# A change to a kernel

A Trainium2 kernel in raw Bass. Each change is traced through the code before it is run; then its result is given, and at the end why.

## The inputs

From the reference program:

~~~python
D_MODEL = 1024
BATCH = 1
SEQ = 256
DEPTH = 2
HY_WIDTH = 768
HY_EMB = 33
HY_FFN = 64
HY_FAST_DECAY_PCT = 0.3
HY_SLOW_DECAY_PCT = 1.5
HY_TARGET = 1e-2
HEAD_DIM = 64
ATT_GROUPS = ((128, 1), (512, 4), (2048, 16))
HEADS_PER_GROUP = 4
N_HEADS = HEADS_PER_GROUP * len(ATT_GROUPS)
ATT_WIDTH = N_HEADS * HEAD_DIM
ATT_OUT = HEADS_PER_GROUP * HEAD_DIM
ROPE_THETA = 10000.0
N_BRANCHES = 2
IN_SPLITS = (3 * HY_WIDTH, ATT_WIDTH, ATT_WIDTH, ATT_WIDTH, D_MODEL, D_MODEL)
IN_COLS = sum(IN_SPLITS)
N_EXPERTS = 16
N_GROUPS = 4
EXPERTS_PER_GROUP = N_EXPERTS // N_GROUPS
TOP_K = 2
D_EXPERT = 512
NORM_EPS = 1e-6
MASK_VALUE = -1e30
kernel_name = "hybrid_hyena_dilated_attn_grouped_moe_encoder"
_drawn_inputs = setup_inputs
def setup_inputs(seed: int = 0) -> dict:
    key = jax.random.key(seed)
    ks = iter(jax.random.split(key, 32))
    def nrm(shape, scale):
        return jax.random.normal(next(ks), shape, jnp.float32) * scale
    D, E, F = D_MODEL, N_EXPERTS, D_EXPERT
    C3 = 3 * HY_WIDTH
    return {
        "x": nrm((BATCH, SEQ, D), 1.0),
        "c": nrm((BATCH, D), 1.0),
        "norm1_g": 1.0 + nrm((DEPTH, D), 0.02),
        "norm2_g": 1.0 + nrm((DEPTH, D), 0.02),
        "w_ada": nrm((DEPTH, D, 6 * D), D ** -0.5),
        "b_ada": nrm((DEPTH, 6 * D), 0.02),
        "w_in": nrm((DEPTH, D, IN_COLS), D ** -0.5),
        "w_sc": nrm((DEPTH, 3, C3), 3 ** -0.5),
        "b_sc": nrm((DEPTH, C3), 0.02),
        "hf_w1": nrm((DEPTH, HY_EMB, HY_FFN), HY_EMB ** -0.5),
        "hf_b1": nrm((DEPTH, HY_FFN), 0.1),
        "hf_w2": nrm((DEPTH, HY_FFN, HY_FFN), HY_FFN ** -0.5),
        "hf_b2": nrm((DEPTH, HY_FFN), 0.1),
        "hf_w3": nrm((DEPTH, HY_FFN, HY_FFN), HY_FFN ** -0.5),
        "hf_b3": nrm((DEPTH, HY_FFN), 0.1),
        "hf_w4": nrm((DEPTH, HY_FFN, 2 * HY_WIDTH), 0.01),
        "hf_freq": 1.0 + nrm((DEPTH, HY_FFN), 0.01),
        "hy_bias": nrm((DEPTH, HY_WIDTH), 0.5),
        "w_br_h": nrm((DEPTH, HY_WIDTH, D), HY_WIDTH ** -0.5),
        "w_br_a": nrm((DEPTH, ATT_OUT, D), ATT_OUT ** -0.5),
        "w_out": nrm((DEPTH, D, D), D ** -0.5),
        "router_w": nrm((D, E), D ** -0.5),
        "router_bias": nrm((E,), 0.01),
        "moe_w1": nrm((DEPTH, E, D, F), D ** -0.5),
        "moe_w3": nrm((DEPTH, E, D, F), D ** -0.5),
        "moe_w2": nrm((DEPTH, E, F, D), F ** -0.5),
        "final_g": 1.0 + nrm((D,), 0.02),
    }
def setup_inputs(seed=0):
    import zlib
    import numpy as np
    out = dict(_drawn_inputs(seed))
    spreads = {}
    factors = {'hf_freq': 8.0, 'final_g': 2.796}
    for name, (base, spread) in spreads.items():
        noise = np.random.default_rng([zlib.crc32(name.encode()), seed]).standard_normal(out[name].shape)
        drawn = base * np.exp(spread * noise) if base else spread * noise
        out[name] = __import__('jax').numpy.asarray(drawn.astype(out[name].dtype))
    for name, factor in factors.items():
        out[name] = (out[name] * factor).astype(out[name].dtype)
    return out
~~~

## The kernel

This version passes the check below. Parts that the changes do not touch are left out, as marked.

~~~python
from collections import deque
from contextlib import ExitStack
import numpy as np
import concourse.bass as bass
from concourse import mybir
F32 = mybir.dt.float32
I32 = mybir.dt.int32
ALU = mybir.AluOpType
ACT = mybir.ActivationFunctionType
AX = mybir.AxisListType
P = 128
D = 1024
SEQ = 256
DEPTH = 2
NT = SEQ // P
ND = D // P
HY = 768
NH_CH = HY // P
NSC = 3 * NH_CH
EMB = 33
FFN = 64
HD = 64
HALF = HD // 2
GROUPS = 3
# ... lines 25 to 28 left out
DILATION = (1, 4, 16)
CLASSES = DILATION[1]
CLASS = SEQ // CLASSES
# ... lines 32 to 38 left out
NF = FE // P
# ... lines 40 to 49 left out
MOE = [(s, m, e) for s in range(STEPS) for m in range(3) for e in range(max(TILES[s]) + 1)]
# ... lines 51 to 71 stand in the diff
C_IOTA = C_TRI + P
# ... lines 73 to 82 left out
C_ALL = C_FOLD + NE
R_N1 = 0
R_WSC = R_N1 + ND
R_BSC = R_WSC + 3 * NSC
R_HYB = R_BSC + NSC
# ... lines 88 to 94 left out
TWOPI_LO = float(2.0 * np.pi - 6.28125)
PI_SAFE = 3.1415925
def constants():
    f64 = np.float64
# ... lines 99 to 116 stand in the diff
    tab[:, C_COS:C_COS + SEQ] = np.tile(np.cos(ang), (P // HALF, 1))
    tab[:, C_SIN:C_SIN + SEQ] = -np.tile(np.sin(ang), (P // HALF, 1))
    tab[:, C_SIN + SEQ:C_SIN + 2 * SEQ] = np.tile(np.sin(ang), (P // HALF, 1))
    row, j = np.arange(P) % CLASS, np.arange(CLASS)
    for t in range(NT):
# ... lines 122 to 124 left out
        near = (row[:, None] - j[None, :]) % (DILATION[2] // CLASSES) == 0
# ... lines 126 to 141 left out
    tab[:, C_UP:C_UP + EPG * EPG] = np.triu(np.ones((EPG, EPG)), 1).reshape(1, -1)
    tab[:, C_TWO:C_TWO + EPG] = TOP_K - 0.5 - np.arange(EPG)
    tab[:, C_ONCE:C_ONCE + EPG] = 0.5 - np.arange(EPG)
# ... lines 145 to 157 stand in the diff
            return ctx.enter_context(nc.sbuf_tensor(name, shape, dt))
        def sem(name):
            return ctx.enter_context(nc.semaphore(name))
        ring = [sb(f"ring{r}", [P, 8 * W]) for r in range(RING)]
        cst = sb("cst", [P, C_ALL])
        x = sb("x", [P, NT, D])
        xn = sb("xn", [P, NT, D])
        hT = sb("hT", [P, ND, SEQ])
        g2b = sb("g2b", [P, D])
        wide = sb("wide", [P, 5 * HY + 2 * NH_CH * SEQ + D + 2 * SEQ])
# ... lines 168 to 173 stand in the diff
        KX = hy[:, 4 * HY:5 * HY]
        x0T = hy[:, 5 * HY:5 * HY + NH_CH * SEQ].rearrange("p (c n) -> p c n", c=NH_CH)
        zvT = hy[:, 5 * HY + NH_CH * SEQ:5 * HY + 2 * NH_CH * SEQ].rearrange("p (c n) -> p c n", c=NH_CH)
        spare = hy[:, 5 * HY:5 * HY + 4 * W]
# ... lines 178 to 180 left out
        vrows = [sb(f"vrow{L}", [R_ALL, P]) for L in range(DEPTH)]
        brow = sb("brow", [DEPTH * 6 * ND, P])
        vTs = [sb(f"vT{L}", [P, R_ALL]) for L in range(DEPTH)]
        bT = sb("bT", [P, DEPTH, 6 * ND])
# ... lines 185 to 191 stand in the diff
        hw1 = sb("hw1", [EMB, DEPTH, FFN])
        hw2 = sb("hw2", [DEPTH * FFN, FFN])
        hw3 = sb("hw3", [DEPTH * FFN, FFN])
# ... lines 195 to 209 left out
        cut = [0]
        def region(size):
            a = area[:, cut[0]:cut[0] + size]
            cut[0] += size
            assert cut[0] <= AREA, cut[0]
# ... lines 215 to 223 stand in the diff
        acc_start = [region(W) for _ in range(2)]
        acc_main = [yatT[:, :, :].rearrange("p c n -> p (c n)"), acc_start[1]]
        cut[0] = 0
        qr = region(GROUPS * 2 * SEQ).rearrange("p (g x n) -> p g x n", g=GROUPS, x=2)
        kr = region(GROUPS * 2 * SEQ).rearrange("p (g x n) -> p g x n", g=GROUPS, x=2)
        v0 = region(NT * GW).rearrange("p (t n) -> p t n", t=NT)
# ... lines 230 to 235 stand in the diff
        ztok = xn[:, :, :].rearrange("p t d -> p (t d)")[:, 0:NT * HY].rearrange("p (t c) -> p t c", t=NT)
        sg = xn[:, :, :].rearrange("p t d -> p (t d)").rearrange("p (b t n) -> p b t n", b=2, t=NT)
        cut[0] = 0
# ... lines 239 to 241 left out
        cut[0] = 0
# ... lines 243 to 270 left out
        part = turned_in[:, ND * 32:].rearrange("p (t s) -> p t s", t=NT)
        better = [region(NT * NG * EPG * EPG).rearrange("p (a e f) -> p a e f", a=NT * NG, e=EPG) for _ in range(3)]
        ahead_g = [region(NT * NG * NG).rearrange("p (t g h) -> p t g h", t=NT, g=NG) for _ in range(3)]
        gscore, grank, chosen = [region(NT * NG).rearrange("p (t g) -> p t g", t=NT) for _ in range(3)]
        xT = hT[:, :, :].rearrange("p k n -> p (k n)").rearrange("p (t k s) -> p t k s", t=NT, k=ND)
        def row(i, tt):
# ... lines 277 to 283 stand in the diff
                return taps0[rows, b * HY + n * HW2:b * HY + (n + 1) * HW2]
            if b == 0:
                return g1b[rows, n * HW2:(n + 1) * HW2]
# ... lines 287 to 296 stand in the diff
        ones = cst[:, C_ONE:C_ONE + P]
        iota = cst[:, C_IOTA:C_IOTA + P]
        desc = cst[:, C_DESC:C_DESC + NE]
# ... lines 300 to 315 left out
        s_rest = sem("s_rest")
# ... lines 317 to 323 stand in the diff
        v_chain = sem("v_chain")
# ... lines 325 to 340 left out
        v_kt = sem("v_kt")
        p_ks = sem("p_ks")
        a_ks = sem("a_ks")
        v_kx = sem("v_kx")
# ... lines 345 to 347 left out
        v_hT = sem("v_hT")
# ... lines 349 to 354 stand in the diff
        a_v = sem("a_v")
# ... lines 356 to 450 left out
        def slot(L, kind, b, half=0):
# ... lines 452 to 454 left out
        for L, kind, b in blocks:
# ... lines 456 to 459 left out
        def released(L, kind, b, half):
# ... lines 461 to 477 left out
            if half == 0:
                return p_half, (L * STEPS + s) * 3 + m + 1
            return (p_up, (L * STEPS + s) * 2 + 1 + m) if m < 2 else (p_down, (L * STEPS + s + 1) * 2)
# ... lines 481 to 490 stand in the diff
            return range(4 * spot, 4 * spot + 4) if L + 1 < DEPTH and s == SPECTRA_STEP else ()
        def nyquist_in(L, s):
            return L + 1 < DEPTH and s == SPECTRA_STEP + 1
        def filter_bank(L, n):
            return bank[(5, 4 if L else 7)[n]]
# ... lines 496 to 500 left out
        def _(sp):
            sp.dma_start(zpos[0:EMB, :], t["zpos"]).then_inc(s_mlp, 16)
            sp.dma_start(hw1[:, :, :], t["hf_w1"].rearrange("l k n -> k l n")).then_inc(s_mlp, 16)
            for n, name in ((0, "hf_b1"), (3, "hf_freq")):
                sp.dma_start(hrow[n:n + 1, :], t[name].rearrange("(a l) n -> a (l n)", a=1)).then_inc(s_mlp, 16)
            for L, kind, b, half in loads:
# ... lines 507 to 524 left out
                elif kind == "moe":
# ... lines 526 to 532 left out
                    name, order = ("moe_w1", "moe_w3", "moe_w2")[m], "(k p) f -> p k f" if m == 2 else "(p k) f -> p k f"
                    part = slice(half * (NF if m == 2 else ND) // 2, (half + 1) * (NF if m == 2 else ND) // 2)
                    sp.dma_start(dst.rearrange("p (k f) -> p k f", f=D if m == 2 else FE)[:, part, :],
                                 t[name][L, experts[e], :, :].rearrange(order, p=P)[:, part, :]).then_inc(landing, 16)
# ... lines 537 to 541 left out
        @block.gpsimd
# ... lines 543 to 550 stand in the diff
                pool.dma_start(vrow[R_N1:R_WSC, :], t["norm1_g"][L, :].rearrange("(k p) -> k p", p=P)).then_inc(s_small, 16)
                pool.dma_start(vrow[R_WSC:R_BSC, :], t["w_sc"][L, :, :].rearrange("j (k p) -> (j k) p", p=P))\
                    .then_inc(s_small, 16)
                pool.dma_start(vrow[R_BSC:R_HYB, :], t["b_sc"][L, :].rearrange("(k p) -> k p", p=P)).then_inc(s_small, 16)
                pool.dma_start(vrow[R_HYB:R_ALL, :], t["hy_bias"][L, :].rearrange("(k p) -> k p", p=P)).then_inc(s_small, 16)
# ... lines 556 to 558 left out
            for L in range(DEPTH):
                if L == 0:
                    _, landing, value = slot(0, "in", 0)
                    pool.wait_ge(landing, value)
                    pool.dma_start(cst[:, C_IC:C_ALL], t["cst"][:, C_IC:C_ALL]).then_inc(s_rest, 16)
# ... lines 564 to 571 left out
                                   .to_broadcast([P, D])).then_inc(s_gbias, 16)
# ... lines 573 to 585 stand in the diff
            pool.wait_ge(s_out, 16 * NT)
        @block.tensor
        def _(pe):
            def mm(dst, lhsT, rhs, start, stop):
                return pe.matmul(dst, lhsT, rhs, start=start, stop=stop, skip_group_check=True)
            for L in range(DEPTH):
# ... lines 592 to 597 left out
                def ada_post(n, l=L):
                    pe.wait_ge(v_ada, l * N_ADA + n + 1)
                    part = acc(l, n)
                    if n // 2 in (2, 5):
                        q = (n // 2 == 5) * 2 + n % 2
# ... lines 603 to 609 stand in the diff
                        for k in range(ND):
                            last = mm(bank[6][half, (n // 2) * ND + k:(n // 2) * ND + k + 1], part[:, k::ND],
# ... lines 612 to 627 left out
                def transposes_to_h():
                    pe.wait_ge(v_xn, L + 1)
                    for k in range(ND):
                        for tt in range(NT):
                            last = pe.transpose(bank[k // 2][:, (k % 2) * SEQ + tt * P:(k % 2) * SEQ + (tt + 1) * P],
                                                xn[:, tt, k * P:(k + 1) * P], ident)
                        if k % 2:
                            last.then_inc(p_tr, 1)
# ... lines 636 to 670 stand in the diff
                    pe.wait_ge(s_mlp23, 16 * 2)
                    for s, w in ((1, hw2), (2, hw3)):
                        pe.wait_ge(a_fh, s)
# ... lines 674 to 680 stand in the diff
                    pe.wait_ge(v_c, 2)
# ... lines 682 to 687 left out
                    pe.transpose(bank[6][:, DEPTH * P:DEPTH * P + DEPTH * 6 * ND], brow[:, :],
                                 ident[0:DEPTH * 6 * ND, 0:DEPTH * 6 * ND]).then_inc(p_vec, 1)
                    pe.wait_ge(v_vec, 4)
                    ada_post(0)
                    ada_post(1)
# ... lines 693 to 702 stand in the diff
                    transposes_to_h()
                for c in range(NSC):
                    w = block_of("in", c // 4)
                    if c >= 4:
                        pe.wait_ge(v_u, L * NSC + c - 3)
                    for k in range(ND):
                        if c == 0 and k % 2 == 0:
                            pe.wait_ge(v_hT, L * 4 + k // 2 + 1)
                        last = mm(bank[c % 4][:, 0:SEQ], w[:, k, (c % 4) * P:(c % 4 + 1) * P], hT[:, k, :],
                                  k == 0, k == ND - 1)
# ... lines 713 to 720 stand in the diff
                    col = NSC * P + g * GW
# ... lines 722 to 725 left out
                    for xx in range(2):
                        for k in range(ND):
                            for hh in range(HPG):
                                a = o + hh * HD + xx * HALF
                                last = mm(bank[4 + g % 2][hh * HALF:(hh + 1) * HALF, xx * SEQ:(xx + 1) * SEQ],
                                          w[:, k, a:a + HALF], hT[:, k, :], k == 0, k == ND - 1)
# ... lines 732 to 744 stand in the diff
                    if u == 0:
                        pe.wait_ge(a_zt, (L + 1) * 4)
# ... lines 747 to 767 stand in the diff
# ... lines 768 to 787 left out
                pe.wait_ge(v_y, (L + 1) * NH_CH)
                mm(bank[1][:, 0:NE], ones, shift_sum, True, True).then_inc(p_sh, 1)
# ... lines 790 to 805 left out
                def scores(tt):
                    if tt:
                        pe.wait_ge(v_s, L * NT + tt)
                    for xx in range(2):
                        for hh in range(HPG):
                            rows = slice(hh * HALF, (hh + 1) * HALF)
                            mm(bank[hh][:, 0:SEQ], qr[rows, 0, xx, tt * P:(tt + 1) * P], kr[rows, 0, xx, :],
                               xx == 0, xx == 1)
                    for c in range(2):
                        part = slice((2 * tt + c) * CLASS, (2 * tt + c + 1) * CLASS)
                        for g in (1, 2):
                            for xx in range(2):
                                for hh in range(HPG):
                                    rows = slice(hh * HALF, (hh + 1) * HALF)
# ... lines 820 to 830 left out
                def values(u):
                    tt, hh = u // HPG, u % HPG
                    pe.wait_ge(a_pt, L * UNITS + u + 1)
                    rows, cols = slice(hh % 2 * HD, hh % 2 * HD + HD), slice(hh * HD, (hh + 1) * HD)
# ... lines 835 to 938 left out
                mm(bank[5][:, NE:2 * NE], ones, rb[oh][:, 0, :], False, True).then_inc(p_pos, 1)
                mm(bank[6][:, 0:NE], ones, rb[oh][:, 0, :], True, False)
                mm(bank[6][:, 0:NE], ones, rb[oh][:, 1, :], False, True).then_inc(p_cnt, 1)
# ... lines 942 to 995 left out
                def scatter(s):
# ... lines 997 to 999 left out
                    for tt in range(NT):
                        for h in range(2):
                            if tt == 0:
                                pe.wait_ge(v_yS, n * 2 + h + 1)
# ... lines 1004 to 1026 stand in the diff
                    if s:
# ... lines 1028 to 1042 left out
                with pe.If(over > 0):
# ... lines 1044 to 1049 left out
                    with pe.Fori(0, NE * TURNS) as i:
# ... lines 1051 to 1058 left out
                        for which in range(2):
                            for half in range(2):
                                pe.wait_ge(X["x_in"], i * 96 + 16 * (2 * which + half + 1))
# ... lines 1062 to 1071 left out
                        for half in range(2):
                            pe.wait_ge(X["x_in"], i * 96 + 16 * (5 + half))
# ... lines 1074 to 1087 left out
        def _(sc):
            sc.dma_start(cst[:, 0:C_CT], t["cst"][:, 0:C_CT]).then_inc(s_id, 16)
# ... lines 1090 to 1094 left out
            sc.dma_start(cst[:, C_CT:C_IC], t["cst"][:, C_CT:C_IC]).then_inc(s_tab, 16)
            sc.wait_ge(p_c, 1)
            sc.activation(stat[:, 0, 0:ND], bank[0][:, 0:ND], ACT.Sigmoid).then_inc(a_c, 1)
            for L in range(DEPTH):
                vT = vTs[L]
                def squares():
# ... lines 1101 to 1104 left out
                    sc.wait_ge(a_chain, L * 4 + 1)
# ... lines 1106 to 1112 stand in the diff
                if L == 0:
                    for s in range(3):
                        sc.wait_ge(v_fu, s + 1)
# ... lines 1116 to 1123 stand in the diff
                    sc.wait_ge(p_u, L * NSC + c + 1)
                    if c >= 2 * NH_CH + 1:
                        sc.wait_ge(v_u, L * NSC + c)
                    dst = x0T[:, c, :] if c < NH_CH else zvT[:, c - NH_CH, :] if c < 2 * NH_CH else tmp[:, 0:SEQ]
                    sc.activation(dst, bank[c % 4][:, 0:SEQ], ACT.Identity,
                                  bias=vT[:, R_BSC + c:R_BSC + c + 1],
                                  scale=vT[:, R_WSC + NSC + c:R_WSC + NSC + c + 1]).then_inc(a_u, 1)
                    for u in spectra_after(L, c):
                        spectrum_kept(u, L)
                for tt in range(NT):
                    for half in range(2):
                        sc.wait_ge(p_zt, L * 4 + 2 * tt + half + 1)
                        sc.activation(ztok[:, tt, half * HW2:(half + 1) * HW2],
                                      bank[tt * 2 + half][:, 0:HW2], ACT.Copy).then_inc(a_zt, 1)
# ... lines 1138 to 1188 left out
                def keep_part(tt):
                    sc.wait_ge(p_part, L * NT + tt + 1)
                    sc.activation(part[:, tt, :], bank[tt][:, 0:P], ACT.Copy).then_inc(a_part, 1)
# ... lines 1192 to 1282 left out
        def _(dv):
# ... lines 1284 to 1292 left out
            def link(ins):
                count[0] += 1
                ins.then_inc(v_chain, 1)
                dv.wait_ge(v_chain, count[0])
            for L in range(DEPTH):
                vT = vTs[L]
# ... lines 1299 to 1303 left out
                def ada_part(n, k, l=L, kind="ada"):
                    w, landing, value = slot(L, kind, n)
                    part, c = acc(l, n), cpad[:, k, 0:1]
# ... lines 1307 to 1314 left out
                    else:
                        dv.scalar_tensor_tensor(part, wk, c, part, ALU.mult, ALU.add).then_inc(v_ada, 1)
# ... lines 1317 to 1319 left out
                def ada_gate(n):
                    if n // 2 in (2, 5):
                        g = g1b if n // 2 == 2 else g2b
                        cols = slice((n % 2) * W, (n % 2 + 1) * W)
                        dv.wait_ge(s_gbias, (L + 1) * 32)
                        dv.wait_ge(p_mod, L * N_ADA + n + 1)
                        dv.tensor_tensor(g[:, cols], bank[7][:, :], g[:, cols], ALU.add).then_inc(v_mod, 1)
# ... lines 1327 to 1339 left out
                def angle(s):
# ... lines 1341 to 1347 stand in the diff
                    link(dv.scalar_tensor_tensor(fu, fk, -TWOPI_LO, fu, ALU.mult, ALU.add))
                    dv.tensor_scalar(fu, fu, PI_SAFE, -PI_SAFE, ALU.min, ALU.max).then_inc(v_fu, 1)
                def shift_and_scale(l):
                    dv.wait_ge(p_mod, l * N_ADA + N_EARLY)
                    cols = slice(0, 2 * ND)
                    link(dv.tensor_tensor(modT[:, cols], bank[0 if l else 6][:, cols], bT[:, l, cols], ALU.add))
                    dv.scalar_tensor_tensor(A1[:, :], modT[:, ND:2 * ND], 1.0, vTs[l][:, R_N1:R_N1 + ND],
# ... lines 1355 to 1385 stand in the diff
                    dv.tensor_copy(hvT[:, :], bank[4][:, 0:4]).then_inc(v_vec, 1)
# ... lines 1387 to 1403 left out
                                   bank[6][:, DEPTH * P:DEPTH * P + DEPTH * 6 * ND]).then_inc(v_vec, 1)
# ... lines 1405 to 1411 stand in the diff
                    norm(L * 2 + 1).then_inc(v_xn, 1)
                to_h()
                for c in range(NSC):
                    dv.wait_ge(a_u, L * NSC + c + 1)
# ... lines 1416 to 1422 left out
                    if c >= 2 * NH_CH:
                        link(last)
# ... lines 1425 to 1430 stand in the diff
                        ada_parts(4, 2 * (c - 2), 2 * (c - 2) + 2)
                    if c in (9, 13):
                        ada_gate(4 + (c - 9) // 4)
                def second_shift_and_scale():
                    dv.wait_ge(p_mod, L * N_ADA + 10)
                    cols = slice(3 * ND, 5 * ND)
# ... lines 1437 to 1463 left out
                def conv_product(u):
                    m, n = u // 2, u % 2
                    if u == 0:
                        dv.wait_ge(v_kx, (L + 1) * 2)
# ... lines 1468 to 1470 left out
                    cols = slice(n * HW2, (n + 1) * HW2)
# ... lines 1472 to 1475 left out
                    dv.tensor_tensor(ct[2], zr, Ks[:, m, cols], ALU.mult)
                    link(dv.tensor_tensor(ct[3], zs, kx, ALU.mult))
                    dv.tensor_tensor(Kr[:, m, cols], ct[0], ct[1], ALU.subtract)
# ... lines 1479 to 1486 stand in the diff
                    for hh in range(HPG):
# ... lines 1488 to 1494 left out
                    dv.tensor_scalar(stat[:, 2, part], stat[:, 0, part], -SCALE, None, ALU.mult).then_inc(v_s, 1)
# ... lines 1496 to 1501 left out
                dv.wait_ge(v_u, (L + 1) * NSC)
# ... lines 1503 to 1535 left out
                for q in range(4):
# ... lines 1537 to 1542 left out
                    for tt in range(NT):
                        dv.wait_ge(a_gate, L * 8 + 2 * q + tt + 1)
                        dv.wait_ge(p_br, L * 8 + 2 * q + tt + 1)
                        cols = slice((q % 2) * W, (q % 2 + 1) * W)
# ... lines 1547 to 1549 left out
                        else:
                            link(dv.tensor_tensor(mtmp, bank[2 + tt][:, :], sg[:, q % 2, tt, :], ALU.mult))
                            dv.tensor_tensor(merged[:, tt, cols], merged[:, tt, cols], mtmp, ALU.add).then_inc(v_br, 1)
                            dv.wait_ge(v_br, L * 8 + 2 * q + tt + 1)
                def add_to_x(n, tt):
                    dv.wait_ge(p_wo, L * 4 + 2 * n + tt + 1)
                    cols = slice(n * W, (n + 1) * W)
                    link(dv.tensor_tensor(mtmp, bank[2 * n + tt][:, :], g1b[:, cols], ALU.mult))
                    dv.tensor_tensor(x[:, tt, cols], x[:, tt, cols], mtmp, ALU.add).then_inc(v_wo, 1)
# ... lines 1559 to 1681 left out
                def accumulate(s):
                    n = L * STEPS + s
                    k = 0
                    for tt in range(NT):
                        for h in range(2):
                            cols = slice(h * W, (h + 1) * W)
# ... lines 1688 to 1695 left out
                for s in range(STEPS):
                    n = L * STEPS + s
                    if s < STEPS - 1:
                        select(s + 1)
# ... lines 1700 to 1706 stand in the diff
                    dv.wait_ge(p_up, n * 2 + 2)
# ... lines 1708 to 1715 left out
                    for h in range(2):
                        cols = slice(h * W, (h + 1) * W)
                        dv.wait_ge(p_down, n * 2 + h + 1)
                        dv.tensor_tensor(yS[:, cols], bank[6 + h][:, :], g2b[:, cols], ALU.mult).then_inc(v_yS, 1)
# ... lines 1720 to 1723 left out
                with dv.If(over > 0):
                    X = spill[L]
                    dv.tensor_tensor(rb[pos_], rb[pos_], both(capc), ALU.subtract).then_inc(X["x_acc"], 1)
                    dv.wait_ge(X["x_acc"], 1)
                    settle(dv)
                    with dv.Fori(0, NE) as e:
                        for b in range(TURNS):
# ... lines 1731 to 1736 left out
                            dv.tensor_scalar(colp, colp, float(b * P), None, ALU.subtract).then_inc(X["x_chain"], 1)
# ... lines 1738 to 1749 left out
                            for h in range(2):
                                cols = slice(h * W, (h + 1) * W)
# ... lines 1752 to 1754 left out
                            for tt in range(NT):
                                for h in range(2):
                                    cols = slice(h * W, (h + 1) * W)
# ... lines 1758 to 1789 left out
~~~

## The check

Each version is built for the chip and then run in the instruction-level simulator with its race detector on. The run must end, and the outputs must be finite and agree with the reference within bounds. A version can fail by a data race, a semaphore race, a deadlock, NaN or inf, wrong values, a read of memory that it has not written, or a refusal by the build. The simulator fills memory that was never written with NaN and refuses most reads of bytes that still belong to an earlier tile.

## Change 1, to the kernel above

~~~diff
--- before.py
+++ after.py
@@ -51,21 +51,24 @@
 TURNS = 2
 W = 512
 HW2 = HY // 2
+TAPS = SEQ + 1
+FOLD = P + 1
 SCALE = HD ** -0.5
 N_ADA = 6 * D // W
 IN_A = 9
 N_EARLY = 4
-FILTER_C = 0
+FILTER_C = 2
 TAPS_STEP, SPECTRA_STEP = 3, 5
 EXTRA_LAST = 3
 RING = 6
 C_ID = 0
 C_ONE = C_ID + P
 C_CT = C_ONE + P
-C_ST = C_CT + NT * SEQ
-C_IC = C_ST + NT * SEQ
-C_IS = C_IC + NT * SEQ
-C_COS = C_IS + NT * SEQ
+C_ST = C_CT + NT * P
+C_IC = C_ST + NT * P
+C_IS = C_IC + NT * FOLD
+C_NYQ = C_IS + NT * FOLD
+C_COS = C_NYQ + FOLD
 C_SIN = C_COS + SEQ
 C_MASK = C_SIN + 2 * SEQ
 C_TRI = C_MASK + NT * KEYS
@@ -99,18 +102,20 @@
     tab = np.zeros((P, C_ALL), f64)
     tab[:, C_ID:C_ID + P] = np.eye(P)
     tok = np.arange(SEQ)
-    fr = np.arange(SEQ)
-    cos = np.cos(2 * np.pi * ((tok[:, None] * fr[None, :]) % (2 * SEQ)) / (2 * SEQ))
-    sin = np.sin(2 * np.pi * ((tok[:, None] * fr[None, :]) % (2 * SEQ)) / (2 * SEQ))
-    sin[:, 0] = (-1.0) ** tok
-    wt = np.full(SEQ, 2.0)
-    wt[0] = 1.0
-    for t in range(NT):
-        rows = slice(t * P, (t + 1) * P)
-        tab[:, C_CT + t * SEQ:C_CT + (t + 1) * SEQ] = cos[rows]
-        tab[:, C_ST + t * SEQ:C_ST + (t + 1) * SEQ] = sin[rows]
-        tab[:, C_IC + t * SEQ:C_IC + (t + 1) * SEQ] = (cos * wt).T[rows] / (2 * SEQ)
-        tab[:, C_IS + t * SEQ:C_IS + (t + 1) * SEQ] = (sin * wt).T[rows] / (2 * SEQ)
+    at, back, g = np.arange(P) + 0.5, np.arange(FOLD), np.arange(P)
+    for m in range(NT):
+        w = 2 * np.pi * (2 * g + m) / (2 * SEQ)
+        fc, fs = np.cos(at[:, None] * w[None, :]), np.sin(at[:, None] * w[None, :])
+        ic, js = (2 * f(w[:, None] * back[None, :]) / (2 * SEQ) for f in (np.cos, np.sin))
+        if m == 0:
+            fs[:, 0] = (-1.0) ** np.arange(P)
+            ic[0] /= 2
+            js[0] = 0.0
+        tab[:, C_CT + m * P:C_CT + (m + 1) * P] = fc
+        tab[:, C_ST + m * P:C_ST + (m + 1) * P] = fs
+        tab[:, C_IC + m * FOLD:C_IC + (m + 1) * FOLD] = ic
+        tab[:, C_IS + m * FOLD:C_IS + (m + 1) * FOLD] = js
+    tab[0, C_NYQ:C_NYQ + FOLD] = -(-1.0) ** back / (2 * SEQ)
     f32 = np.float32
     inv = f32(10000.0) ** (-np.arange(HALF, dtype=f32) / f32(HALF))
     ang = (tok.astype(f32)[None, :] * inv[:, None]).astype(f64)
@@ -145,13 +150,17 @@
     tab[:, C_FOLD:C_FOLD + NE] = np.arange(P)[:, None] % 32 == np.arange(NE)[None, :]
     t = np.linspace(0.0, 1.0, SEQ, dtype=f32).astype(f64)
     deltas = np.linspace(np.log(1e-2) / 1.5, np.log(1e-2) / 0.3, HY, dtype=f32).astype(f64)
-    dec = np.exp(-t[:, None] * np.abs(deltas)[None, :])
-    decay = dec.reshape(NT, P, HY).transpose(1, 0, 2)
+    steps = np.arange(P)
+    taps = np.stack([np.stack([steps, SEQ - 1 - steps]), np.stack([steps + 1, SEQ - steps])])
+    dec = np.exp(-np.append(t, 0.0)[taps][..., None] * np.abs(deltas))
+    dec[taps == SEQ] = 0.0
+    decay = dec.transpose(2, 0, 1, 3)
     bands = (EMB - 1) // 2
     ww = (f32(2.0 * np.pi) * tok.astype(f32)[:, None] / f32(SEQ))
     ff = np.linspace(1e-4, bands - 1, bands, dtype=f32)[None, :]
+    order = np.concatenate([np.arange(P + 1), np.arange(SEQ - 1, P - 1, -1)])
     zz = np.concatenate([t[:, None], np.cos((ff * ww).astype(f64)), -np.sin((ff * ww).astype(f64))], axis=1)
-    return (tab.astype(f32), np.ascontiguousarray(decay.astype(f32)), np.ascontiguousarray(zz.T.astype(f32)))
+    return (tab.astype(f32), np.ascontiguousarray(decay.astype(f32)), np.ascontiguousarray(zz[order].T.astype(f32)))
 def trunk_kernel(nc, t, out):
     with ExitStack() as ctx:
         def sb(name, shape, dt=F32):
@@ -168,6 +177,8 @@
         hy = wide[:, 0:5 * HY + 2 * NH_CH * SEQ]
         g1b = wide[:, 5 * HY + 2 * NH_CH * SEQ:5 * HY + 2 * NH_CH * SEQ + D]
         yatT = wide[:, 5 * HY + 2 * NH_CH * SEQ + D:].rearrange("p (c n) -> p c n", c=2)
+        attended = yatT.rearrange("p c n -> p (c n)")
+        zpos = attended[:, 0:TAPS]
         extra = [wide[:, r * 8 * W:(r + 1) * 8 * W] for r in range(2)]
         Kr = hy[:, 0:2 * HY].rearrange("p (m c) -> p m c", m=2)
         Ks = hy[:, 2 * HY:4 * HY].rearrange("p (m c) -> p m c", m=2)
@@ -185,7 +196,7 @@
         b2 = sb("b2", [P, DEPTH, 2, ND])
         n2 = sb("n2", [P, DEPTH, ND])
         hvT = sb("hvT", [DEPTH * FFN, 4])
-        fh = sb("fh", [DEPTH * FFN, SEQ])
+        fh = sb("fh", [DEPTH * FFN, TAPS])
         modT = sb("modT", [P, 6 * ND])
         A1 = sb("A1", [P, ND])
         A2 = sb("A2", [P, ND])
@@ -215,9 +226,8 @@
             return a
         decays = [region(2 * NT * HY).rearrange("p (b t c) -> p b t c", b=2, t=NT),
                   hy[:, 5 * HY:].rearrange("p (b t c) -> p b t c", b=2, t=NT)]
-        fu = region(SEQ)
-        fk = region(SEQ)
-        zpos = yatT[:, 0, :]
+        fu = region(TAPS)
+        fk = region(TAPS)
         taps0 = region(2 * HY)
         tmp = region(SEQ)
         cut[0] = AREA - 2 * W
@@ -230,6 +240,7 @@
         v12 = region(CLASSES * GW).rearrange("p (r n) -> p r n", r=CLASSES)
         turned = v12[:, 0:2, :].rearrange("p r n -> p (r n)").rearrange("p (x n) -> p x n", x=2)
         crossed = v12[:, 2:4, :].rearrange("p r n -> p (r n)").rearrange("p (x n) -> p x n", x=2)
+        folded = kr.rearrange("p g x n -> p (g x n)").rearrange("p (c h n) -> p c h n", c=NH_CH, h=2)
         ct = [region(HW2) for _ in range(4)]
         acc_next = [area[:, cut[0] - (b + 1) * W:cut[0] - b * W] for b in range(2)]
         pT = region(KEYS)
@@ -277,7 +288,6 @@
             a = rt_at + (i * NT + tt) * NE
             return area[:, a:a + NE + 4]
         fing = g1b
-        attended = yatT.rearrange("p c n -> p (c n)")
         def hw4(l, b, n):
             rows = slice(l * FFN, (l + 1) * FFN)
             if l == 0:
@@ -287,10 +297,11 @@
             return (attended, turned_in)[n][rows, 0:HW2]
         bank = [ctx.enter_context(nc.psum_tensor(f"bank{i}", [P, 512], F32)) for i in range(8)]
         ident = cst[:, C_ID:C_ID + P]
-        ctab = cst[:, C_CT:C_CT + NT * SEQ].rearrange("p (t f) -> p t f", t=NT)
-        stab = cst[:, C_ST:C_ST + NT * SEQ].rearrange("p (t f) -> p t f", t=NT)
-        ictab = cst[:, C_IC:C_IC + NT * SEQ].rearrange("p (t f) -> p t f", t=NT)
-        istab = cst[:, C_IS:C_IS + NT * SEQ].rearrange("p (t f) -> p t f", t=NT)
+        ctab = cst[:, C_CT:C_CT + NT * P].rearrange("p (m f) -> p m f", m=NT)
+        stab = cst[:, C_ST:C_ST + NT * P].rearrange("p (m f) -> p m f", m=NT)
+        ictab = cst[:, C_IC:C_IC + NT * FOLD].rearrange("p (m i) -> p m i", m=NT)
+        istab = cst[:, C_IS:C_IS + NT * FOLD].rearrange("p (m i) -> p m i", m=NT)
+        nyquist = cst[0:1, C_NYQ:C_NYQ + FOLD]
         rcos = cst[:, C_COS:C_COS + SEQ]
         rsin = cst[:, C_SIN:C_SIN + 2 * SEQ]
         tri = cst[:, C_TRI:C_TRI + P]
@@ -317,7 +328,8 @@
         s_mlp = sem("s_mlp")
         s_mlp23 = sem("s_mlp23")
         s_small = sem("s_small")
-        s_filter = sem("s_filter")
+        s_taps = sem("s_taps")
+        s_decay = sem("s_decay")
         s_gbias = sem("s_gbias")
         s_out = sem("s_out")
         s_fing = sem("s_fing")
@@ -349,6 +361,7 @@
         p_u = sem("p_u")
         a_u = sem("a_u")
         v_u = sem("v_u")
+        v_fold = sem("v_fold")
         p_qk = sem("p_qk")
         v_qk = sem("v_qk")
         p_v = sem("p_v")
@@ -481,10 +494,10 @@
         def acc(L, n):
             return acc_main[n % 2] if n >= N_EARLY else (acc_next if L else acc_start)[n % 2]
         def spectra_after(L, c):
-            u = 4 + 2 * (c - FILTER_C)
+            u = 2 * (c - FILTER_C)
             return range(u, u + 2) if L == 0 and c >= FILTER_C and u < 8 else ()
         def nyquist_after(L, c):
-            return L == 0 and c == FILTER_C + 2
+            return L == 0 and c == FILTER_C + 4
         def taps_in(L, s, spot):
             return range(4 * spot, 4 * spot + 4) if L + 1 < DEPTH and s == TAPS_STEP else ()
         def spectra_in(L, s, spot):
@@ -543,8 +556,8 @@
         def _(pool):
             pool.dma_start(hw2[:, :], t["hf_w2"].rearrange("l k n -> (l k) n")).then_inc(s_mlp23, 16)
             pool.dma_start(hw3[:, :], t["hf_w3"].rearrange("l k n -> (l k) n")).then_inc(s_mlp23, 16)
-            pool.dma_start(taps0[0:FFN, :], t["hf_w4"][0, :, :]).then_inc(s_filter, 16)
-            pool.dma_start(decays[0][:, 0, :, :], t["decay"]).then_inc(s_filter, 16)
+            pool.dma_start(taps0[0:FFN, :], t["hf_w4"][0, :, :]).then_inc(s_taps, 16)
+            pool.dma_start(decays[0], t["decay"]).then_inc(s_decay, 16)
             pool.dma_start(brow[:, :], t["b_ada"].rearrange("l (k p) -> (l k) p", p=P)).then_inc(s_small, 16)
             for L in range(DEPTH):
                 vrow = vrows[L]
@@ -573,13 +586,13 @@
                 pool.wait_ge(p_br, (L + 1) * 8)
                 settle(pool)
                 if L + 1 < DEPTH:
-                    pool.dma_start(decays[1][:, 0, :, :], t["decay"]).then_inc(s_filter, 16)
+                    pool.dma_start(decays[1], t["decay"]).then_inc(s_decay, 16)
                     pool.wait_ge(p_lg, L + 1)
                     settle(pool)
                     for b in range(2):
                         for n in range(2):
                             pool.dma_start(hw4(1, b, n), t["hf_w4"][1, :, b * HY + n * HW2:b * HY + (n + 1) * HW2])\
-                                .then_inc(s_filter, 16)
+                                .then_inc(s_taps, 16)
             pool.wait_ge(p_up, DEPTH * STEPS * 2)
             settle(pool)
             pool.dma_start(fing, t["final_g"].rearrange("(a n) -> a n", a=1).to_broadcast([P, D])).then_inc(s_fing, 16)
@@ -603,7 +616,7 @@
                         if q >= 1:
                             pe.wait_ge(v_mod, l * 4 + q)
                         elif l == 0:
-                            pe.wait_ge(v_kx, 2)
+                            pe.wait_ge(a_ks, 8)
                         mm(bank[7][:, :], ones, part, True, True).then_inc(p_mod, 1)
                     elif n // 2 in (3, 4):
                         half = slice(n % 2 * 64, n % 2 * 64 + 64)
@@ -636,35 +649,27 @@
                 def taps(u, l):
                     if u == 0:
                         pe.wait_ge(a_fh, 3)
-                        pe.wait_ge(s_filter, (2, 7)[l] * 16)
-                    b, lt, n = 1 - u // (2 * NT), u // 2 % NT, u % 2
+                        pe.wait_ge(s_taps, (1, 5)[l] * 16)
+                    b, lt, n = u // (2 * NT), u // 2 % NT, u % 2
                     if u >= 2:
-                        pe.wait_ge(v_kt, l * 10 + u - 1)
-                    mm(filter_bank(l, n)[:, 0:HW2], fh[l * FFN:(l + 1) * FFN, lt * P:(lt + 1) * P],
+                        pe.wait_ge(v_kt, l * 12 + u - 1)
+                    first = (0, FOLD)[lt] if b == 0 else (1, P)[lt]
+                    mm(filter_bank(l, n)[:, 0:HW2], fh[l * FFN:(l + 1) * FFN, first:first + P],
                        hw4(l, b, n), True, True).then_inc(p_kt, 1)
                 def spectrum(u, l):
                     b, m, n = u // 4, u // 2 % 2, u % 2
                     if u < 2:
-                        pe.wait_ge(v_kt, (l + 1) * 10)
+                        pe.wait_ge(v_kt, (l + 1) * 12)
                         pe.wait_ge(s_tab, 16)
                     else:
                         pe.wait_ge(a_ks, l * 8 + u - 1)
-                    for lt in range(NT):
-                        last = mm(filter_bank(l, n)[:, 0:HW2], (ctab, stab)[b][:, lt, m * P:(m + 1) * P],
-                                  decays[l][:, b, lt, n * HW2:(n + 1) * HW2], lt == 0, lt == NT - 1)
-                    last.then_inc(p_ks, 1)
-                def nyquist(l):
-                    pe.wait_ge(a_ks, (l + 1) * 8)
-                    for n in range(2):
-                        for lt in range(NT):
-                            last = mm(filter_bank(l, n)[0:1, 0:HW2], stab[:, lt, 0:1],
-                                      decays[l][:, 0, lt, n * HW2:(n + 1) * HW2], lt == 0, lt == NT - 1)
-                    last.then_inc(p_ks, 1)
+                    mm(filter_bank(l, n)[:, 0:HW2], (ctab, stab)[b][:, m, :],
+                       decays[l][:, b, (m + b) % 2, n * HW2:(n + 1) * HW2], True, True).then_inc(p_ks, 1)
                 if L == 0:
                     pe.wait_ge(s_id, 16)
                     pe.wait_ge(s_mlp, 16 * N_MLP)
                     pe.transpose(bank[4][:, 0:4], hrow, ident[0:4, 0:4]).then_inc(p_hv, 1)
-                    mm(bank[7][:, 0:SEQ], hw1[:, :, :].rearrange("k l n -> k (l n)"), zpos[0:EMB, :], True, True)\
+                    mm(bank[7][:, 0:TAPS], hw1[:, :, :].rearrange("k l n -> k (l n)"), zpos[0:EMB, :], True, True)\
                         .then_inc(p_fil, 1)
                     pe.wait_ge(s_c, 16)
                     pe.transpose(bank[0][:, 0:ND], crow, ident[0:ND, 0:ND]).then_inc(p_c, 1)
@@ -674,7 +679,7 @@
                         settle(pe)
                         for l in range(DEPTH):
                             rows = slice(l * FFN, (l + 1) * FFN)
-                            last = mm(bank[7][rows, 0:SEQ], w[rows, :], fh[rows, :], True, True)
+                            last = mm(bank[7][rows, 0:TAPS], w[rows, :], fh[rows, :], True, True)
                         last.then_inc(p_fil, 1)
                     for u in range(8):
                         taps(u, 0)
@@ -693,10 +698,6 @@
                     ada(2)
                     transposes_to_h()
                     ada_post(2)
-                    spectrum(0, 0)
-                    spectrum(1, 0)
-                    spectrum(2, 0)
-                    spectrum(3, 0)
                     ada(3)
                     ada_post(3)
                 else:
@@ -713,8 +714,6 @@
                     last.then_inc(p_u, 1)
                     for u in spectra_after(L, c):
                         spectrum(u, L)
-                    if nyquist_after(L, c):
-                        nyquist(L)
                     if c in (7, 11, 15):
                         ada_post(4 + (c - 7) // 4)
                 def project(g):
@@ -732,13 +731,13 @@
                     last.then_inc(p_qk, 1)
                 def conv_turn():
                     pe.wait_ge(v_kx, (L + 1) * 2)
-                    pe.wait_ge(v_u, (L + 1) * NSC)
+                    pe.wait_ge(v_fold, (L + 1) * NH_CH)
                     for tt in range(NT):
                         for half in range(2):
                             for j in range(3):
                                 c = half * 3 + j
                                 last = pe.transpose(bank[tt * 2 + half][:, j * P:(j + 1) * P],
-                                                    zvT[:, c, tt * P:(tt + 1) * P], ident)
+                                                    folded[:, c, tt, :], ident)
                             last.then_inc(p_zt, 1)
                 def conv_spectrum(u):
                     m, n = u // 2, u % 2
@@ -747,21 +746,21 @@
                     if u >= 2:
                         pe.wait_ge(v_z, L * 4 + u - 1)
                     for s, tab in enumerate((ctab, stab)):
-                        for tt in range(NT):
-                            last = mm(bank[2 * (u % 2) + s][:, 0:HW2], tab[:, tt, m * P:(m + 1) * P],
-                                      ztok[:, tt, n * HW2:(n + 1) * HW2], tt == 0, tt == NT - 1)
+                        last = mm(bank[2 * (u % 2) + s][:, 0:HW2], tab[:, m, :],
+                                  ztok[:, (m + s) % 2, n * HW2:(n + 1) * HW2], True, True)
                     last.then_inc(p_z, 1)
                 def conv_back(c):
                     if c == 0:
                         pe.wait_ge(v_z, (L + 1) * 4)
                     if c >= 4:
                         pe.wait_ge(v_y, L * NH_CH + c - 3)
-                    q = 0
-                    for spec, tab in ((Kr, ictab), (Ks, istab)):
-                        for m in range(2):
-                            last = mm(bank[c % 4][:, 0:SEQ], spec[:, m, c * P:(c + 1) * P], tab[:, m, :],
-                                      q == 0, q == 3)
-                            q += 1
+                    part = slice(c * P, (c + 1) * P)
+                    even, odd = bank[c % 4][:, 0:FOLD], bank[c % 4][:, SEQ:SEQ + FOLD]
+                    mm(even, Kr[:, 0, part], ictab[:, 0, :], True, False)
+                    mm(even, Ks[:, 1, part], istab[:, 1, :], False, False)
+                    mm(even, Ks[0:1, 0, part], nyquist, False, True)
+                    mm(odd, Ks[:, 0, part], istab[:, 0, :], True, False)
+                    last = mm(odd, Kr[:, 1, part], ictab[:, 1, :], False, True)
                     last.then_inc(p_y, 1)
                 pe.wait_ge(v_kx, (L + 1) * 2)
                 project(0)
@@ -1004,23 +1003,19 @@
                             if n:
                                 pe.wait_ge(v_acc, (n - 1) * 4 + k + 1)
                             if L + 1 < DEPTH and k == 2 and s + 1 in (TAPS_STEP, TAPS_STEP + 1):
-                                pe.wait_ge(v_kt, (L + 1) * 10 + 4 * (s + 2 - TAPS_STEP))
+                                pe.wait_ge(v_kt, (L + 1) * 12 + 4 * (s + 2 - TAPS_STEP))
                             if L + 1 < DEPTH and k == 2 and s + 1 in (SPECTRA_STEP, SPECTRA_STEP + 1):
                                 pe.wait_ge(a_ks, (L + 1) * 8 + 4 * (s + 2 - SPECTRA_STEP))
-                            if k == 2 and nyquist_in(L, s + 1):
-                                pe.wait_ge(v_kx, (L + 2) * 2)
                             k += 1
                             mm(bank[2 + 2 * tt + h][:, :], selT[:, tt * P:(tt + 1) * P],
                                yS[:, h * W:(h + 1) * W], True, True).then_inc(p_sc, 1)
                 def next_filter(s, spot):
-                    if taps_in(L, s, spot) or spectra_in(L, s, spot) or (spot == 0 and nyquist_in(L, s)):
+                    if taps_in(L, s, spot) or spectra_in(L, s, spot):
                         pe.wait_ge(v_acc, (L * STEPS + s - 1 + spot) * 4)
                     for u in taps_in(L, s, spot):
                         taps(u, L + 1)
                     for u in spectra_in(L, s, spot):
                         spectrum(u, L + 1)
-                    if spot == 0 and nyquist_in(L, s):
-                        nyquist(L + 1)
                 pe.wait_ge(a_xn, L + 1)
                 gather(0)
                 for s in range(STEPS):
@@ -1106,7 +1101,7 @@
                     sc.activation(rs[:, :], ss[:, :], ACT.Sqrt, bias=eps[:, :]).then_inc(a_sq, 1)
                 def spectrum_kept(u, l):
                     b, m, n = u // 4, u // 2 % 2, u % 2
-                    sc.wait_ge(p_ks, l * 9 + u + 1)
+                    sc.wait_ge(p_ks, l * 8 + u + 1)
                     sc.activation((Kr, Ks)[b][:, m, n * HW2:(n + 1) * HW2], filter_bank(l, n)[:, 0:HW2], ACT.Copy)\
                       .then_inc(a_ks, 1)
                 sc.wait_ge(v_layer, L + 1)
@@ -1116,8 +1111,6 @@
                         sc.activation(fh[:, :], fu, ACT.Sin).then_inc(a_fh, 1)
                     sc.wait_ge(s_x, 16 * NT)
                     squares()
-                    for u in range(4):
-                        spectrum_kept(u, 0)
                 else:
                     squares()
                 for c in range(NSC):
@@ -1341,7 +1334,7 @@
                     dv.wait_ge(p_fil, s + 1)
                     if s:
                         dv.wait_ge(a_fh, s)
-                    link(dv.tensor_scalar(fu, bank[7][:, 0:SEQ], hvT[:, s:s + 1], hvT[:, 3:4], ALU.add, ALU.mult))
+                    link(dv.tensor_scalar(fu, bank[7][:, 0:TAPS], hvT[:, s:s + 1], hvT[:, 3:4], ALU.add, ALU.mult))
                     link(dv.tensor_scalar(fk, fu, INV2PI, MAGIC, ALU.mult, ALU.add))
                     link(dv.tensor_scalar(fk, fk, MAGIC, None, ALU.subtract))
                     link(dv.scalar_tensor_tensor(fu, fk, -TWOPI_HI, fu, ALU.mult, ALU.add))
@@ -1355,31 +1348,24 @@
                                             ALU.add, ALU.mult).then_inc(v_A1, 1)
                     dv.wait_ge(v_A1, l + 1)
                 def decayed(u, l):
-                    decay = decays[l]
-                    b, lt, n = 1 - u // (2 * NT), u // 2 % NT, u % 2
+                    b, lt, n = u // (2 * NT), u // 2 % NT, u % 2
                     if u == 0:
-                        dv.wait_ge(s_filter, (2, 7)[l] * 16)
+                        dv.wait_ge(s_decay, (l + 1) * 16)
                     dv.wait_ge(p_kt, l * 8 + u + 1)
-                    cols = slice(n * HW2, (n + 1) * HW2)
-                    dv.tensor_tensor(decay[:, b, lt, cols], filter_bank(l, n)[:, 0:HW2], decay[:, 0, lt, cols], ALU.mult)\
-                      .then_inc(v_kt, 1)
-                    if u == 2 * NT:
-                        dv.wait_ge(v_kt, l * 10 + 2)
-                        link(dv.memset(decay[0:1, 1, 0, :], 0.0))
-                def directions(l):
-                    decay = decays[l]
-                    dv.wait_ge(v_kt, l * 10 + 8)
-                    dv.tensor_tensor(decay[:, 0, :, :], decay[:, 0, :, :], decay[:, 1, :, :], ALU.add).then_inc(v_kt, 1)
-                    dv.wait_ge(v_kt, l * 10 + 9)
-                    dv.scalar_tensor_tensor(decay[:, 1, :, :], decay[:, 1, :, :], -2.0, decay[:, 0, :, :],
-                                            ALU.mult, ALU.add).then_inc(v_kt, 1)
+                    taps = decays[l][:, b, lt, n * HW2:(n + 1) * HW2]
+                    dv.tensor_tensor(taps, filter_bank(l, n)[:, 0:HW2], taps, ALU.mult).then_inc(v_kt, 1)
+                def butterfly(l, half):
+                    d = decays[l]
+                    a, b = ((d[:, 0, :, :], d[:, 1, :, :]), (d[:, :, 0, :], d[:, :, 1, :]))[half]
+                    dv.wait_ge(v_kt, l * 12 + 8 + 2 * half)
+                    dv.tensor_tensor(a, a, b, ALU.add).then_inc(v_kt, 1)
+                    dv.wait_ge(v_kt, l * 12 + 9 + 2 * half)
+                    dv.scalar_tensor_tensor(b, b, -2.0, a, ALU.mult, ALU.add).then_inc(v_kt, 1)
                 def nyquist_row(l):
                     dv.wait_ge(a_ks, (l + 1) * 8)
-                    dv.wait_ge(p_ks, (l + 1) * 9)
                     link(dv.tensor_copy(KX[:, :], Kr[:, 0, :]))
-                    for n in range(2):
-                        last = dv.tensor_copy(KX[0:1, n * HW2:(n + 1) * HW2], filter_bank(l, n)[0:1, 0:HW2])
-                    last.then_inc(v_kx, 1)
+                    dv.tensor_copy(KX[0:1, :], Ks[0:1, 0, :]).then_inc(v_kx, 1)
+                    dv.wait_ge(v_kx, l * 2 + 1)
                     dv.memset(Ks[0:1, 0, :], 0.0).then_inc(v_kx, 1)
                 if L == 0:
                     dv.wait_ge(p_hv, 1)
@@ -1405,7 +1391,6 @@
                     dv.wait_ge(v_vec, 4)
                     norm(1).then_inc(v_xn, 1)
                     ada_copy(2)
-                    directions(0)
                     ada_copy(3)
                     shift_and_scale(0)
                 else:
@@ -1425,6 +1410,13 @@
                         z = zvT[:, c - 2 * NH_CH, :]
                         last = dv.tensor_tensor(z, z, dst, ALU.mult)
                     last.then_inc(v_u, 1)
+                    if c >= 2 * NH_CH:
+                        dv.wait_ge(v_u, L * NSC + c + 1)
+                        pair = folded[:, c - 2 * NH_CH, :, :]
+                        dv.tensor_tensor(pair[:, 0, :], z[:, 0:P], z[:, SEQ - 1:P - 1:-1], ALU.add)
+                        dv.tensor_tensor(pair[:, 1, :], z[:, 0:P], z[:, SEQ - 1:P - 1:-1], ALU.subtract).then_inc(v_fold, 1)
+                    if L == 0 and c < 2:
+                        butterfly(0, c)
                     if c and nyquist_after(L, c - 1):
                         nyquist_row(L)
                     if c >= 2:
@@ -1479,8 +1471,12 @@
                     dv.tensor_tensor(Ks[:, m, cols], ct[2], ct[3], ALU.add).then_inc(v_z, 1)
                 def conv_out(c):
                     dv.wait_ge(p_y, L * NH_CH + c + 1)
-                    link(dv.scalar_tensor_tensor(zvT[:, c, :], zvT[:, c, :], vT[:, R_HYB + c:R_HYB + c + 1],
-                                                 bank[c % 4][:, 0:SEQ], ALU.mult, ALU.add))
+                    even, odd = bank[c % 4][:, 0:FOLD], bank[c % 4][:, SEQ:SEQ + FOLD]
+                    near, far, hyb = zvT[:, c, 0:P], zvT[:, c, P:SEQ], vT[:, R_HYB + c:R_HYB + c + 1]
+                    dv.scalar_tensor_tensor(near, near, hyb, even[:, 1:FOLD], ALU.mult, ALU.add)
+                    link(dv.scalar_tensor_tensor(far, far, hyb, even[:, P - 1::-1], ALU.mult, ALU.add))
+                    dv.tensor_tensor(near, near, odd[:, 1:FOLD], ALU.add)
+                    link(dv.tensor_tensor(far, far, odd[:, P - 1::-1], ALU.subtract))
                     dv.tensor_tensor(x0T[:, c, :], x0T[:, c, :], zvT[:, c, :], ALU.mult).then_inc(v_y, 1)
                 def softmax(tt):
                     part = slice(tt * HPG, (tt + 1) * HPG)
@@ -1700,7 +1696,8 @@
                     for u in taps_in(L, s, 0):
                         decayed(u, L + 1)
                     if L + 1 < DEPTH and s == TAPS_STEP + 1:
-                        directions(L + 1)
+                        butterfly(L + 1, 0)
+                        butterfly(L + 1, 1)
                     if nyquist_in(L, s):
                         nyquist_row(L + 1)
                     dv.wait_ge(a_sil, n + 1)
~~~

### Trace

1. The diff in order.
   - Constants: `TAPS`=257, `FOLD`=129, `FILTER_C`=2, shrunken tables, and a new `C_NYQ` row.
   - `constants()`: half-sample tables; decay becomes [128,2,2,768]; positions are reordered to 257 columns.
   - Views: `zpos` is 257 columns of `attended`; `fh`, `fu`, `fk` take 257; `folded` aliases `kr`.
   - Semaphores: `s_filter` splits into `s_taps` and `s_decay`; `v_fold` is new; `v_kt` counts 12 a layer and `p_ks` 8.
   - PE: taps, spectra, conv_turn, conv_spectrum and conv_back change; nyquist is removed.
   - ACT: `spectrum_kept` counts, and four early calls are removed.
   - DVE: `decayed`, `butterfly`, `nyquist_row`, folding and `conv_out`.

2. Tap order. `order` is 0..128 then 255..128, 257 entries. For b=0, lt=0 takes columns 0..127 (taps 0..127), and lt=1 takes 129..256 (taps 255..128), which matches `SEQ - 1 - steps`. For b=1, `first`=1 gives taps 1..128. `first`=128 gives 128,255,...,129, where the decay index is 256,255,...,129. Is the first entry wrong? `dec[taps == SEQ] = 0.0` kills it, and the old memset of backward tap 0 is no longer needed because taps start at 1. `np.append(t, 0.0)` has 257 entries, so index 256 is legal.

3. Spectrum algebra. Forward tap i sits at i+0.5 and backward tap i+1 at -(i+0.5), so butterfly half 0 gives sum and difference (b becomes -2b+(a+b) = a-b). Folding i against 255-i gives cos(w(256-x)) = (-1)^k cos(wx) and sin the opposite sign. Cosine therefore needs the sum for even k and sine the difference, which is index `(m + b) % 2`: 0,1 for m=0 and 1,0 for m=1. Both selections agree, as does `(m + s) % 2` for z.

4. Nyquist. At k=256 the cosine at i+0.5 is zero and the sine is (-1)^i, which `fs[:, 0]` holds for m=0. `Ks[0:1, 0, :]` thus carries it. `nyquist_row` copies it to `KX` row 0, waits `v_kx` l*2+1, then clears it. The product leaves S1*S2 in Ks row 0. The true real part is -S1*S2, and `C_NYQ` carries the minus sign with (-1)^back/512. Row 0 of `js` is 0, so the odd matmul ignores that row. The sign closes.

5. Inverse. The two half shifts add to one, so y[n] is at position n+1. Near n=0..127 reads columns 1..128. Far n=128..255 reads 255-n, that is 127..0, which is `P - 1::-1`. Even-k cosine and odd-k sine are symmetric about 128; the other pair is antisymmetric, matching the added and subtracted `odd`. The values agree.

6. PSUM in `conv_back`. The even group uses columns 0..128 and the odd group 256..384 of one bank. Does the second `start` destroy the first sum? The Trainium skill's PSUM page says the first-matmul flag clears bits and not data. The even group has received its last matmul by then, so nothing accumulates into it afterwards. Each `conv_out` operation reads one PSUM tensor and one SBUF tensor, which is legal. Bank reuse keeps the `v_y` wait.

7. Layer 0 counts. `v_kt`: 8 from `decayed`, then butterflies at DVE c=0 and c=1 reach 12. PE asks for 12 after block c=2; DVE needs only `a_u` 1 and 2, so no cycle. Spectra run at c=2..5. ACT keeps 0,1 at c=2 and 6,7 at c=5, giving `a_ks`=8. DVE runs `nyquist_row` at c=7 (`nyquist_after` is c=6). PE `ada_post(4)` at c=7 waits `a_ks` 8, which ends the ACT reads of bank 7. The former DVE read of that bank is gone, so the weaker wait is sufficient.

8. Layer 1 counts. `s_taps` gets 1+4=5 increments, matching `(1, 5)`. `s_decay` reaches 32. PE scatter waits 12+4 and 12+8 around the tap steps; butterflies at step 4 lift `v_kt` to 24, which the step 5 spectrum asks for. `a_ks` reaches 16, and `nyquist_row(1)` at step 6 touches no PSUM. The removed `v_kx` wait guarded a bank read that no longer exists.

9. Wider decay DMA in layer 1. It now also covers the `zvT` half of `hy[:, 5*HY:]`. Is `zvT` still live? Its last reader shown is `conv_out`, whose `v_y` increments precede the branch matmuls counted by `p_br`, and pool waits `p_br`. `spare` overlaps these bytes too; its users are left out.

10. Space. `fu` and `fk` add two floats. Regions: 3072+514+1536+256 = 5378. The attention layout already reaches 6144 before `pT`. With at least 320 keys AREA is at least 6464, so `acc_start` at AREA-1024 begins at 5440 or later if KEYS is that large. KEYS is left out.

11. `folded` in `kr`. `kr` is 3*2*256 = 1536 columns, and `folded` needs 6*2*128 = 1536. In layer 0 these bytes are also `decays[0]` columns 1536..3071. The first fold is at DVE c=12, after the `a_ks` wait at c=7, so PE reads of the decays are over. DVE waits `v_u` before folding z, and the second fold's increment follows the first on one in-order queue. PE waits `v_fold` 6 a layer. This also implies that ACT has read banks 0..3.

12. Is `kr` overwritten while conv_turn still reads `folded`? `project(0)` comes first on PE, and conv_turn can only follow it. A rotation of group 0 writing `kr[:, 0]` (folded chunks 0 and 1) right after `p_qk` would overlap the transposes. The rotation and the DVE call order lie in lines left out, so the overlap is neither shown nor excluded. It stays the main open danger.

13. Reversed slices. `z[:, SEQ - 1:P - 1:-1]` is 255..128 and `even[:, P - 1::-1]` is 127..0, both 128 long and in bounds. The VectorE page admits step -1 in its conditions for the packed modes, so the engine can take it; how the builder slices is not shown.

14. Weighing. Every printed algebraic and counting suspicion closes. The riskiest new access is PE reading `folded` in `kr`; its producer side is closed by `pe.wait_ge(v_fold, (L + 1) * NH_CH)`, while its overwriting side is not visible. The forecast is a pass, with a data race on `kr` as the leading alternative.

Verdict before the run: it passes the check (chance of passing: 66 in 100).

### Result

The version passed the check.

## Why change 1 passed

A near version deadlocked:

~~~text
DeadlockException: Deadlock detected!
simulate(): machine quiescent with 56 timeline(s) still parked — deadlock:
  core 0 I-1197: parked on SemWait { wait: SyncWait { sync_type: semaphore, id: 179, ant_name: Some("p_br"), wait_mode: sem_ge_imm, wait_value: Some(8), wait_reg: None }, receive_overhead_ns: 8 }
  core 0 I-1363: parked on SemWait { wait: SyncWait { sync_type: semaphore, id: 149, ant_name: Some("a_ks"), wait_mode: sem_ge_imm, wait_value: Some(3), wait_reg: None }, receive_overhead_ns: 29 }
[cut]
~~~

From that version to this one:

~~~diff
--- before.py
+++ after.py
@@ -495,5 +495,5 @@
             return acc_main[n % 2] if n >= N_EARLY else (acc_next if L else acc_start)[n % 2]
         def spectra_after(L, c):
-            u = 4 + 2 * (c - FILTER_C)
+            u = 2 * (c - FILTER_C)
             return range(u, u + 2) if L == 0 and c >= FILTER_C and u < 8 else ()
         def nyquist_after(L, c):
~~~

The tightest point is the start of layer 0's spectra. `u = 2 * (c - FILTER_C)` with `FILTER_C` equal to 2 gives u = 0,1 at c=2, then 2,3, 4,5 and 6,7 at c=5. In `spectrum`, u below 2 waits for `v_kt` and `s_tab`. Every later u waits `a_ks` at `l * 8 + u - 1`, so u=2 needs 1, which `spectrum_kept(0, 0)` supplies. All eight run and `a_ks` reaches 8.

The near version computed `4 + 2 * (c - FILTER_C)`. At c=2 that begins with u=4, and no printed call issues u=0 to 3 for layer 0. PE then waits for `a_ks` 3 while ACT's `spectrum_kept(4, 0)` waits for `p_ks` 5; both counts are 0 and only these two engines raise them.

The message shows I-1363 parked on `a_ks` with value 3, which is u=4 in layer 0. I-1197, parked on `p_br` 8, is likely the Pool queue's `pool.wait_ge(p_br, (L + 1) * 8)`, a wait further downstream. The message names neither engine.

The deciding rule comes from the code: a wait needs an increment that does not itself depend on that wait. The same instructions on a chip: not run.

The trace in hindsight. The forecast was right. Step 7 decided it: spectra at c=2 to 5 and `a_ks` reaching 8. It did not walk the waits `a_ks` at u-1, where the near version stops.

Step 6 is false in "Each `conv_out` operation reads one PSUM tensor and one SBUF tensor". Four of the five do; the last multiplies `x0T[:, c, :]` by `zvT[:, c, :]`, both in SBUF.

Step 10 rested on an unprinted `KEYS`, and step 12 on unprinted rotation and call order. Step 9 left the users of `spare` unseen, and step 13 the builder's handling of reversed slices. The pass settles all four for the check only as far as the run executed them, the feared race on `kr` included; it settles nothing about the chip.

To carry over. When a change moves the loop trip at which a numbered, self-throttled chain starts, compute the first index issued and confirm that its wait is met by something issued before it.
